# Cross-attention key, query and part of the value products moved onto the paired GEMM path, with the residual rows held in DRAM meanwhile

A Trainium2 kernel in Tile, reviewed for correctness before it was run.

## The reference

~~~python
import jax, jax.numpy as jnp
from jax import lax
import numpy as np
D_MODEL = 2048
BATCH = 1
SEQ = 256
DEPTH = 1
N_MEM = 256
RET_HEADS = 8
RET_QK_DIM = 128
RET_V_DIM = 256
D_RET_QK = RET_HEADS * RET_QK_DIM
D_RET_V = RET_HEADS * RET_V_DIM
RET_CHUNK = 128
RNN_WIDTH = D_MODEL
RNN_BLOCKS = 16
RNN_BLOCK = RNN_WIDTH // RNN_BLOCKS
RNN_CONV = 4
RG_C = 8.0
XA_HEADS = 4
XA_HEAD_DIM = D_MODEL // XA_HEADS
D_FF = 5632
FFN_CONV = 3
ROPE_BASE = 10000.0
NORM_EPS = 1e-6
GN_EPS = 1e-5
MAX_POS_OFFSET = 1024
kernel_name = "hybrid_retention_rglru_gated_merge"
def rmsnorm(x, w):
    xf = x.astype(jnp.float32)
    y = xf * lax.rsqrt(jnp.mean(xf * xf, axis=-1, keepdims=True) + NORM_EPS)
    return (y * w.astype(jnp.float32)).astype(x.dtype)
def rotary(x, positions):
    d = x.shape[-1]
    half = d // 2
    inv_freq = ROPE_BASE ** (-jnp.arange(0, half, dtype=jnp.float32) * 2.0 / d)
    ang = positions.astype(jnp.float32)[..., None] * inv_freq
    cos = jnp.cos(ang)[:, :, None, :].astype(x.dtype)
    sin = jnp.sin(ang)[:, :, None, :].astype(x.dtype)
    x1, x2 = x[..., :half], x[..., half:]
    return jnp.concatenate([x1 * cos - x2 * sin, x2 * cos + x1 * sin], axis=-1)
def causal_dwconv(x, w, bias):
    k, c = w.shape
    y = lax.conv_general_dilated(
        x, w[:, None, :].astype(x.dtype), window_strides=(1,), padding=((k - 1, 0),),
        dimension_numbers=("NWC", "WIO", "NWC"), feature_group_count=c)
    return y + bias.astype(x.dtype)
def chunkwise_retention(q, k, v):
    dtype = v.dtype
    q = q.astype(jnp.float32)
    k = k.astype(jnp.float32)
    v = v.astype(jnp.float32)
    b, s, h, dk = q.shape
    dv = v.shape[-1]
    n = RET_CHUNK
    c = s // n
    log_gamma = jnp.log1p(-(2.0 ** (-5.0 - jnp.arange(h, dtype=jnp.float32))))
    idx = jnp.arange(n, dtype=jnp.float32)
    rel = idx[:, None] - idx[None, :]
    causal = rel >= 0
    d_intra = jnp.where(causal[None], jnp.exp(log_gamma[:, None, None] * jnp.where(causal, rel, 0.0)[None]), 0.0)
    q_decay = jnp.exp(log_gamma[None, :] * (idx[:, None] + 1.0))
    k_decay = jnp.exp(log_gamma[None, :] * (n - 1.0 - idx[:, None]))
    chunk_decay = jnp.exp(log_gamma * n)
    qc = q.reshape(b, c, n, h, dk)
    kc = k.reshape(b, c, n, h, dk)
    vc = v.reshape(b, c, n, h, dv)
    scores = jnp.einsum("bcnhd,bcmhd->bchnm", qc, kc) * d_intra
    inner = jnp.einsum("bchnm,bcmhe->bcnhe", scores, vc)
    kv = jnp.einsum("bcmhd,bcmhe->bchde", kc * k_decay[None, None, :, :, None], vc)
    def step(state, kv_c):
        return state * chunk_decay[None, :, None, None] + kv_c, state
    init = jnp.zeros((b, h, dk, dv), jnp.float32)
    _, prev = lax.scan(step, init, jnp.moveaxis(kv, 1, 0))
    prev = jnp.moveaxis(prev, 0, 1)
    cross = jnp.einsum("bcnhd,bchde->bcnhe", qc * q_decay[None, None, :, :, None], prev)
    return (inner + cross).reshape(b, s, h, dv).astype(dtype)
def head_groupnorm(x, w):
    xf = x.astype(jnp.float32)
    mu = jnp.mean(xf, axis=-1, keepdims=True)
    xc = xf - mu
    var = jnp.mean(xc * xc, axis=-1, keepdims=True)
    y = xc * lax.rsqrt(var + GN_EPS) * w.astype(jnp.float32).reshape(x.shape[2], x.shape[3])
    return y.astype(x.dtype)
def rg_lru(xr, w_a, b_a, w_x, b_x, lam):
    b, s, w = xr.shape
    xb = xr.reshape(b, s, RNN_BLOCKS, RNN_BLOCK)
    gate_r = jax.nn.sigmoid(jnp.einsum("bsgi,gij->bsgj", xb, w_a).reshape(b, s, w) + b_a)
    gate_i = jax.nn.sigmoid(jnp.einsum("bsgi,gij->bsgj", xb, w_x).reshape(b, s, w) + b_x)
    log_a = -RG_C * gate_r.astype(jnp.float32) * jax.nn.softplus(-lam.astype(jnp.float32))
    a = jnp.exp(log_a)
    u = jnp.sqrt(-jnp.expm1(2.0 * log_a)) * (gate_i * xr).astype(jnp.float32)
    def combine(left, right):
        a_l, b_l = left
        a_r, b_r = right
        return a_l * a_r, a_r * b_l + b_r
    _, hseq = lax.associative_scan(combine, (a, u), axis=1)
    return hseq.astype(xr.dtype)
def memory_cross_attention(hn, mem_n, w_q, w_k, w_v, w_o):
    b, s, _ = hn.shape
    m = mem_n.shape[1]
    q = (hn @ w_q).reshape(b, s, XA_HEADS, XA_HEAD_DIM)
    k = (mem_n @ w_k).reshape(b, m, XA_HEADS, XA_HEAD_DIM)
    v = (mem_n @ w_v).reshape(b, m, XA_HEADS, XA_HEAD_DIM)
    logits = jnp.einsum("bshd,bmhd->bhsm", q, k).astype(jnp.float32) * (XA_HEAD_DIM ** -0.5)
    p = jax.nn.softmax(logits, axis=-1).astype(v.dtype)
    o = jnp.einsum("bhsm,bmhd->bshd", p, v).reshape(b, s, D_MODEL)
    return o @ w_o
def conv_gated_ffn(hn, w_up, conv_w, conv_b, w_down):
    up = causal_dwconv(hn @ w_up, conv_w, conv_b)
    gate, val = jnp.split(up, 2, axis=-1)
    return (jax.nn.silu(gate) * val) @ w_down
def setup_inputs(seed: int = 0) -> dict:
    key = jax.random.key(seed)
    ks = jax.random.split(key, 32)
    f32 = jnp.float32
    d_in = 2 * D_RET_QK + 2 * D_RET_V + 2 * RNN_WIDTH + 2 * D_MODEL
    def dense(k, shape, fan_in, scale=1.0):
        return jax.random.normal(k, shape, f32) * (scale * fan_in ** -0.5)
    def gain(k, shape):
        return 1.0 + 0.02 * jax.random.normal(k, shape, f32)
    def bias(k, shape):
        return 0.01 * jax.random.normal(k, shape, f32)
    u = jax.random.uniform(ks[10], (DEPTH, RNN_WIDTH), f32, 0.9, 0.999)
    start = jax.random.randint(ks[2], (BATCH, 1), 0, MAX_POS_OFFSET, dtype=jnp.int32)
    return {
        "x": jax.random.normal(ks[0], (BATCH, SEQ, D_MODEL), f32),
        "mem": jax.random.normal(ks[1], (BATCH, N_MEM, D_MODEL), f32),
        "positions": start + jnp.arange(SEQ, dtype=jnp.int32)[None, :],
        "norm_mix_w": gain(ks[3], (DEPTH, D_MODEL)),
        "w_in": dense(ks[4], (DEPTH, D_MODEL, d_in), D_MODEL),
        "ret_gn_w": gain(ks[5], (DEPTH, D_RET_V)),
        "rnn_conv_w": dense(ks[6], (DEPTH, RNN_CONV, RNN_WIDTH), RNN_CONV),
        "rnn_conv_b": bias(ks[7], (DEPTH, RNN_WIDTH)),
        "rg_w_a": dense(ks[8], (DEPTH, RNN_BLOCKS, RNN_BLOCK, RNN_BLOCK), RNN_BLOCK),
        "rg_b_a": bias(ks[9], (DEPTH, RNN_WIDTH)),
        "rg_w_x": dense(ks[11], (DEPTH, RNN_BLOCKS, RNN_BLOCK, RNN_BLOCK), RNN_BLOCK),
        "rg_b_x": bias(ks[12], (DEPTH, RNN_WIDTH)),
        "rg_lambda": jnp.log(u) - jnp.log1p(-u),
        "w_proj_ret": dense(ks[13], (DEPTH, D_RET_V, D_MODEL), D_RET_V),
        "w_proj_rnn": dense(ks[14], (DEPTH, RNN_WIDTH, D_MODEL), RNN_WIDTH),
        "w_mix_out": dense(ks[15], (DEPTH, D_MODEL, D_MODEL), D_MODEL, 0.5),
        "norm_xa_w": gain(ks[16], (DEPTH, D_MODEL)),
        "norm_mem_w": gain(ks[17], (DEPTH, D_MODEL)),
        "xa_w_q": dense(ks[18], (DEPTH, D_MODEL, D_MODEL), D_MODEL),
        "xa_w_k": dense(ks[19], (DEPTH, D_MODEL, D_MODEL), D_MODEL),
        "xa_w_v": dense(ks[20], (DEPTH, D_MODEL, D_MODEL), D_MODEL),
        "xa_w_o": dense(ks[21], (DEPTH, D_MODEL, D_MODEL), D_MODEL, 0.5),
        "norm_ffn_w": gain(ks[22], (DEPTH, D_MODEL)),
        "ffn_w_up": dense(ks[23], (DEPTH, D_MODEL, 2 * D_FF), D_MODEL),
        "ffn_conv_w": dense(ks[24], (DEPTH, FFN_CONV, 2 * D_FF), FFN_CONV),
        "ffn_conv_b": bias(ks[25], (DEPTH, 2 * D_FF)),
        "ffn_w_down": dense(ks[26], (DEPTH, D_FF, D_MODEL), D_FF, 0.5),
        "final_norm_w": gain(ks[27], (D_MODEL,)),
    }
def reference(x, mem, positions, norm_mix_w, w_in, ret_gn_w, rnn_conv_w, rnn_conv_b,
              rg_w_a, rg_b_a, rg_w_x, rg_b_x, rg_lambda, w_proj_ret, w_proj_rnn, w_mix_out,
              norm_xa_w, norm_mem_w, xa_w_q, xa_w_k, xa_w_v, xa_w_o,
              norm_ffn_w, ffn_w_up, ffn_conv_w, ffn_conv_b, ffn_w_down, final_norm_w):
    b, s, _ = x.shape
    sizes = [D_RET_QK, D_RET_QK, D_RET_V, D_RET_V, RNN_WIDTH, RNN_WIDTH, D_MODEL, D_MODEL]
    offsets = [int(o) for o in np.cumsum(sizes)[:-1]]
    h = x
    for l in range(DEPTH):
        hn = rmsnorm(h, norm_mix_w[l])
        q, k, v, g_ret, xr, yr, g_a, g_b = jnp.split(hn @ w_in[l], offsets, axis=-1)
        q = rotary(q.reshape(b, s, RET_HEADS, RET_QK_DIM), positions)
        k = rotary(k.reshape(b, s, RET_HEADS, RET_QK_DIM), positions) * (RET_QK_DIM ** -0.5)
        v = v.reshape(b, s, RET_HEADS, RET_V_DIM)
        ret = head_groupnorm(chunkwise_retention(q, k, v), ret_gn_w[l]).reshape(b, s, D_RET_V)
        ret_out = jax.nn.silu(g_ret) * ret
        xr = causal_dwconv(xr, rnn_conv_w[l], rnn_conv_b[l])
        hr = rg_lru(xr, rg_w_a[l], rg_b_a[l], rg_w_x[l], rg_b_x[l], rg_lambda[l])
        rnn_out = jax.nn.gelu(yr) * hr
        merged = (jax.nn.sigmoid(g_a) * (ret_out @ w_proj_ret[l])
                  + jax.nn.sigmoid(g_b) * (rnn_out @ w_proj_rnn[l]))
        h = h + merged @ w_mix_out[l]
        hn = rmsnorm(h, norm_xa_w[l])
        mem_n = rmsnorm(mem, norm_mem_w[l])
        h = h + memory_cross_attention(hn, mem_n, xa_w_q[l], xa_w_k[l], xa_w_v[l], xa_w_o[l])
        hn = rmsnorm(h, norm_ffn_w[l])
        h = h + conv_gated_ffn(hn, ffn_w_up[l], ffn_conv_w[l], ffn_conv_b[l], ffn_w_down[l])
    return rmsnorm(h, final_norm_w)
_drawn_inputs = setup_inputs
def setup_inputs(seed=0):
    import zlib
    import numpy as np
    out = dict(_drawn_inputs(seed))
    spreads = {}
    factors = {'norm_mix_w': 7.754,
     'ret_gn_w': 8.0,
     'rnn_conv_b': 8.0,
     'rg_b_a': 39.434,
     'rg_b_x': 29.796,
     'norm_xa_w': 8.0,
     'norm_mem_w': 8.0,
     'norm_ffn_w': 20.173,
     'ffn_conv_b': 40.672,
     'final_norm_w': 7.972}
    for name, (base, spread) in spreads.items():
        noise = np.random.default_rng([zlib.crc32(name.encode()), seed]).standard_normal(out[name].shape)
        drawn = base * np.exp(spread * noise) if base else spread * noise
        out[name] = __import__('jax').numpy.asarray(drawn.astype(out[name].dtype))
    for name, factor in factors.items():
        out[name] = (out[name] * factor).astype(out[name].dtype)
    return out
~~~

## The kernel before

This version passed the check below.

Parts that the change does not touch are left out, as marked.

~~~python
from contextlib import ExitStack, nullcontext
import numpy as np
import concourse.bass as bass
import concourse.tile as tile
from concourse import mybir
from concourse._compat import with_exitstack
F32 = mybir.dt.float32
F32R = mybir.dt.float32r
I32 = mybir.dt.int32
U16 = mybir.dt.uint16
AF = mybir.ActivationFunctionType
ALU = mybir.AluOpType
AX = mybir.AxisListType
P = 128
D = 2048
S = 256
NT = D // P
HEADS = 8
DK = 128
DV = 256
XH = 4
XD = D // XH
FF = 5632
NF = FF // P
BW = 512
KC = 4
KH = 2
RAW_BUFS = 3
PART_BUFS = 6
AHEAD = 2
WARM = 7
FREE = 300
RG_WAIT = 3
EPS = 1e-6
GN_EPS = 1e-5
FF_PARTS = [4, 4, 3]
EARLY = [2, 2, 4, 4, 4]
SEVEN = (2, 5)
SEVEN_O = (3, 5)
SEVEN_U = (4,)
SEVEN_V = (5,)
O_Q, O_K, O_V, O_G = 0, 1024, 2048, 4096
O_XR, O_YR, O_GA, O_GB = 6144, 8192, 10240, 12288
C_INVF, C_SIGN, C_DEC = 0, 1, 2
C_WIDTH = C_DEC + HEADS * S
def constants():
# ... lines 47 to 52 left out
    c[:, C_SIGN] = np.where(np.arange(P) < half, 1.0, -1.0)
    rel = np.arange(S, dtype=np.float64)[None, :] - np.arange(P, dtype=np.float64)[:, None]
    for h in range(HEADS):
        lg = np.log1p(-(2.0 ** (-5.0 - h)))
        dec = np.where(rel >= 0, np.exp(lg * np.maximum(rel, 0.0)), 0.0) * DK**-0.5
        c[:, C_DEC + h * S : C_DEC + (h + 1) * S] = dec
    return c
def both(w, c, seven=SEVEN, row=0, nk=NT, apart=BW):
    return w, row, nk, (c, c + apart, seven)
def weight_plan():
    plan = []
    for g in range(2):
        keys = [("w_in", 0, NT, c + g * BW) for c in (O_Q, O_K)]
        values = [("w_in", 0, NT, O_V + b * BW) for b in range(2)]
        plan += keys + [both("w_in", O_V + 1024, SEVEN_V)] if g else [keys[0], values[0], keys[1], values[1]]
        plan.append(both("w_in", O_G + g * 1024))
    for b in range(4):
        plan += [("w_in", 0, NT, c + b * BW) for c in (O_XR, O_YR)]
    plan += [("w_in", 0, NT, O_GB + b * BW) for b in range(2)] + [both("w_proj_rnn", 0)]
    plan += [both("w_in", O_GB + 1024), both("w_proj_rnn", 1024)]
    plan += [both(w, c + b * BW) for w, c in (("w_in", O_GA), ("w_proj_ret", 0)) for b in (0, 2)]
    plan += [("w_mix_out", 0, NT, b * BW) for b in range(4)]
    plan += [(w, 0, NT, b * BW) for b in range(4) for w in ("xa_w_k", "xa_w_q")]
    plan += [("xa_w_v", 0, NT, b * BW) for b in range(4)]
    plan += [both("xa_w_o", 0, SEVEN_O)] + [("xa_w_o", 0, NT, b * BW) for b in (2, 3)]
    for kind, *a in ff_plan():
        if kind == "down" and sum(a) < NF // 4:
            plan += [both("ffn_w_down", b * BW, SEVEN, a[0] * BW, 4 * a[1]) for b in (0, 2)]
        elif kind == "down":
            plan += [("ffn_w_down", a[0] * BW, 4 * a[1], b * BW) for b in range(4)]
        else:
            plan.append(both("ffn_w_up", a[0] * BW, SEVEN_U, apart=FF))
    return plan
def gate_up_at():
    return [w for w, *_ in weight_plan()].index("ffn_w_up")
def ff_plan():
    out, b0 = [], 0
    for nb_ in FF_PARTS:
        ups = [("up", b) for b in range(b0, b0 + nb_)]
# ... lines 92 to 96 left out
    return out + [("down",) + before]
def pieces(i, nk, c):
    sizes = EARLY if i < 2 else [KH] * (nk // KH) if isinstance(c, tuple) else [KC] * (nk // KC)
    return [(sum(sizes[:j]), n) for j, n in enumerate(sizes)]
def in_turn(products):
    return [c for o in products for c in o[:-1]] + [o[-1] for o in products]
def by_halves(products):
    return [c for part in (slice(0, 2), slice(2, 4)) for o in products for c in o[part]]
def weight_stream():
    out = [
        [(w, row + k * P, n, (*c[:2], k // KH in c[2]) if isinstance(c, tuple) else c) for k, n in pieces(i, nk, c)]
        for i, (w, row, nk, c) in enumerate(weight_plan())
    ]
    out[:2] = [[one for pair in zip(*out[:2]) for one in pair]]
    out[-4:-1] = [in_turn(out[-4:-1])]
    i = [c[0][0] for c in out].index("w_mix_out")
    out[i : i + 3] = [by_halves(out[i : i + 3])]
    return [one for chunks in out for one in chunks]
def chunk(inputs, name, row, n, c):
    if isinstance(c, tuple):
        a, b = (chunk(inputs, name, row, n, one) for one in c[:2])
        order = (b[:, 0], a[:, 0], b[:, 1], a[:, 1]) if c[2] else (a[:, 0], a[:, 1], b[:, 0], b[:, 1])
        return np.stack(order, axis=1)
    w = np.asarray(inputs[name])[0][row : row + n * P, c : c + BW].reshape(n, P, BW)
    return w.transpose(1, 0, 2)
def weights_in_order(inputs):
# ... lines 123 to 125 left out
def hybrid_layer(
    ctx: ExitStack,
    tc: tile.TileContext,
    x: bass.AP,
    mem: bass.AP,
    positions: bass.AP,
    rg_w_a: bass.AP,
    rg_w_x: bass.AP,
    final_norm_w: bass.AP,
    wall: bass.AP,
    consts: bass.AP,
    head: bass.AP,
    x_t: bass.AP,
    mem_t: bass.AP,
    by_feature: bass.AP,
    out: bass.AP,
):
    nc = tc.nc
    act, dve, pe, pool, sp = nc.scalar, nc.vector, nc.tensor, nc.gpsimd, nc.sync
    cp = ctx.enter_context(tc.tile_pool(name="cp", bufs=1))
    wp = ctx.enter_context(tc.tile_pool(name="wp", bufs=2))
    bp = ctx.enter_context(tc.tile_pool(name="bp", bufs=29))
    tp = ctx.enter_context(tc.tile_pool(name="tp", bufs=10))
    sp_ = ctx.enter_context(tc.tile_pool(name="sp", bufs=2))
    pm = ctx.enter_context(tc.tile_pool(name="pm", bufs=3, space=bass.MemoryType.PSUM))
    px = ctx.enter_context(tc.tile_pool(name="px", bufs=2, space=bass.MemoryType.PSUM))
    count = [0]
    def nm(s):
        count[0] += 1
        return f"{s}_{count[0]}"
    def big(shape, dt=F32, s="b"):
        return bp.tile(shape, dt, tag="big", name=nm(s))
    def tmp(s="t"):
        return tp.tile([P, 2, S], F32, tag="tmp", name=nm(s))
    def acc():
        return pm.tile([P, 2, BW], F32, tag="acc", name=nm("acc"))
    def small(shape=(P, 2, S)):
        return px.tile(list(shape), F32, tag="sm", name=nm("sm"))
    def load_rows(src, c, cs=slice(0, BW), t=None):
        if t is None:
            t = big([P, 2, BW], s="nat")
        rows = src[0].rearrange("(t p) d -> p t d", p=P)
        sp.dma_start(out=t[:, :, cs], in_=rows[:, :, c * BW + cs.start : c * BW + cs.stop])
        return t
    def load(out, in_, pin):
        i = sp.dma_start(out=out, in_=in_)
        if pin:
            tc.keep_in_program_order(i)
    def load_half(src, i):
        t = big([P, 2 * BW], s="nat")
        load(t, src[0, i // 2 * P : (i // 2 + 1) * P, i % 2 * 2 * BW : (i % 2 + 1) * 2 * BW], src is x)
        return t
    NF2 = 2 * NF
    pa = cp.tile([P, P], F32, name="pa")
    pb = cp.tile([P, 80], F32, name="pb")
    pf = cp.tile([P, 4, NF2], F32, name="pf")
    cid = cp.tile([P, C_DEC], F32, name="cid")
    invf = cid[:, C_INVF : C_INVF + 1]
    sign = cid[:, C_SIGN : C_SIGN + 1]
    ones = cp.tile([P, P], F32, name="ones")
    dve.memset(ones, 1.0)
    mhalf = cp.tile([P, 8], F32, name="mhalf")
    dve.memset(mhalf, -0.5)
    early = sp_.tile([P, 1], F32, tag="pt3", bufs=2, name="early")
    act.activation(early, ones[:, 0:1], AF.Identity, scale=ones[:, 1:2])
    warm = px.tile([P, 2, S], F32, tag="sm", name="warm")
    for _ in range(WARM):
        pe.matmul(warm[:, 0, 0:P], ones, ones, start=True, stop=True)
    def mm(*a, **k):
        tc.keep_in_program_order(pe.matmul(*a, **k))
    plan = weight_plan()
    stream = weight_stream()
    ahead, taken, gemms = [], [0], [0]
    xin = []
    def load_x(n):
# ... lines 201 to 206 left out
    behind = []
    in_order = {sum(len(pieces(i, a[2], a[3])) for i, a in enumerate(plan[: gate_up_at()])) + 5}
    def prefetch(n):
        while len(ahead) < n and taken[0] < len(stream):
            i = taken[0]
            name, row, nk, c = stream[i]
            taken[0] += 1
            if i == 0:
                both = wp.tile([P, KC, BW], F32, tag="raw", bufs=RAW_BUFS, name=nm("raw"))
                flat = both.rearrange("p k n -> p (k n)")[:, 0 : NT + KH * (S + BW)]
                cut = NT + S + BW
                for cs in (slice(0, cut), slice(cut, NT + KH * (S + BW))):
                    load(flat[:, cs], head[:, cs], True)
                both = flat[:, NT:].rearrange("p (k n) -> p k n", k=KH)
                scale0.append(flat[:, 0:NT])
                landed.append(flat[:, 0:1])
# ... lines 223 to 239 left out
            else:
                raw = wp.tile([P, KC, BW], F32, tag="raw", bufs=RAW_BUFS, name=nm("raw"))
# ... lines 242 to 278 left out
    def weight_parts(src, pieces_=None):
        n = src.shape[1]
        hi, lo = (wp.tile([P, KH, BW], F32R, tag=a, bufs=PART_BUFS, name=nm(a)) for a in ("hi", "lo"))
# ... lines 282 to 285 left out
    def split_first(src):
        hi, lo = (wp.tile([P, KH, BW], F32R, tag=a, bufs=PART_BUFS, name=nm(a)) for a in ("hi", "lo"))
# ... lines 288 to 303 left out
    pending, step = [], [0]
    def later(n, fn):
        pending.append((step[0] + n + 1, fn))
    def chunks(nk, w, row, c):
        i = gemms[0]
        assert plan[i] == (w, row, nk, c), (i, w, row, nk, c)
# ... lines 310 to 325 left out
    def products_n(o, sx, hi, lo, tt, start, stop):
# ... lines 327 to 332 left out
        yield
    def steps_n(w, row, st, nk, col):
        a = acc()
        first = gemms[0] == 0
        for k0, n, parts in chunks(nk, w, row, col):
            def tile_(tt, kk):
                k = k0 + kk
                hi, lo = parts[kk]
                return products_n(a[:, tt, :], st[k // 2][:, k % 2, :], hi, lo, tt, k == 0, k == nk - 1)
            if first and k0 == 0:
                for kk in range(n):
                    for _ in zip(*(tile_(tt, kk) for tt in range(2))):
                        pass
            else:
                for tt in range(2):
                    for kk in range(n):
                        for _ in tile_(tt, kk):
                            pass
                    if tt == 0 and isinstance(st, Pairs):
                        st[min(NT, k0 + 3 * n) // 2 - 1]
            yield a
    def gemm_n(*args):
        return ended(steps_n(*args))
    token_sums = {}
    def sums_of(t, src=None, scale=None):
        if id(t) in token_sums:
            return token_sums[id(t)][1]
        if src is None:
            src = big([P, 2, S], s="g")
            dve.tensor_tensor(
                out=src, in0=t[:, :, 0:S].bitcast(F32), in1=t[:, :, S:BW].bitcast(F32), op=ALU.add
            )
        o = big([P, 2, 4, P], F32R, s="ts")
        s = tmp("tq").rearrange("p a (b n) -> p (a b) n", b=2)
        a = src.rearrange("p j (i n) -> p (j i) n", i=2)
        dve.tensor_tensor(out=s[:, 0:2], in0=a[:, 0:2], in1=a[:, 1::2], op=ALU.subtract)
        dve.tensor_tensor(out=s[:, 2], in0=s[:, 1], in1=a[:, 0], op=ALU.subtract)
        dve.tensor_tensor(out=s[:, 3], in0=a[:, 2], in1=s[:, 2], op=ALU.add)
        if scale is None:
            act.copy(o[:, 0], s)
            dve.tensor_tensor(out=o[:, 1], in0=s, in1=o[:, 0].bitcast(F32), op=ALU.subtract)
        else:
            act.mul(o[:, 0], s, scale)
            dve.scalar_tensor_tensor(
                out=o[:, 1], in0=s, scalar=scale, in1=o[:, 0].bitcast(F32), op0=ALU.mult, op1=ALU.subtract
            )
        token_sums[id(t)] = (t, o)
        return o
    def with_sums(out, seven, src, scale=None):
        t = split_pair(src, scale)
        if len(out) in seven:
            sums_of(t, src, scale)
        out.append(t)
    def steps_pair(w, row, st, nk, c1, c2, seven=SEVEN):
        last = max(seven)
        banks, begun = {}, set()
        banks["p2"], banks["p4"] = (lambda a: (a[:, 0, :], a[:, 1, :]))(acc())
        banks["x3"], banks["n"] = (small((P, BW)) for _ in range(2))
        def rows_of(name, left, right, end):
            o = banks[name]
            for i, (a, b) in enumerate(((0, 0), (1, 0), (0, 1))):
                mm(o, left[a], right[b], start=name not in begun, stop=end and i == 2, skip_group_check=True)
                begun.add(name)
        o1 = o2 = None
        for k0, n, parts in chunks(nk, w, row, (c1, c2, seven)):
            k2 = k0 // KH
            for i in seven:
                if k2 < i <= k2 + 3 and (not isinstance(st, list) or i < len(st)):
                    sums_of(st[i])
            t = st[k2]
            own = [
                [(t[:, j, i * P : (i + 1) * P], t[:, j, S + i * P : S + (i + 1) * P]) for j in range(2)]
                for i in range(2)
            ]
            if k2 in seven:
                if "p1" not in banks:
                    for a, b in (("p1", "p6"), ("p7", "x5")):
                        two = acc()
                        banks[a], banks[b] = two[:, 0, :], two[:, 1, :]
                ts = sums_of(t)
                s3, s1, s2, s4 = ((ts[:, 0, i, :], ts[:, 1, i, :]) for i in range(4))
# ... lines 414 to 416 left out
                if k2 == last:
                    o1, o2 = (big([P, 2, BW], s="o") for _ in range(2))
                    with tc.high_priority(FREE):
                        act.copy(o1[:, 0, :], banks["p1"])
                        for o, a, b, op in (
# ... lines 422 to 427 left out
            else:
                end = k0 + n == nk
                for b, names in enumerate((("p2", "p4"), ("x3", "n"))):
                    for tt, name in enumerate(names):
                        for j in range(KH):
                            rows_of(name, own[tt][j], parts[b * KH + j], end and j == KH - 1)
            yield o1, o2
        with tc.high_priority(FREE):
            for o, a in ((o1[:, 0, :], "p2"), (o1[:, 1, :], "p4"), (o2[:, 0, :], "x3"), (o2[:, 1, :], "n")):
                dve.tensor_tensor(out=o, in0=o, in1=banks[a], op=ALU.add)
    def pair(*args):
        return ended(steps_pair(*args))
    def product(o, l, r, start, stop):
        for i, (a, b) in enumerate(((l[0], r[0]), (l[0], r[1]), (l[1], r[0]))):
            mm(o, a, b, start=start and i == 0, stop=stop and i == 2, skip_group_check=True)
    def halves(t, j, cs=slice(0, S)):
        return t[:, j, cs], t[:, j, S + cs.start : S + cs.stop]
    def by_dma(rows, then, wait=1, pin=False):
        planes = big([P, 2, 2, BW], U16, s="pl")
        turned_ = big([P, 2, 4, S], U16, s="pt")
        words = rows.bitcast(U16).rearrange("p t (n h) -> p t h n", h=2)
        for tt in range(2):
            with tc.high_priority(FREE):
                act.copy(planes[:, tt], words[:, tt])
            turning = sp.dma_start_transpose(
                out=turned_.rearrange("p h f s -> p (h f) s")[:, :, tt * P : (tt + 1) * P],
                in_=planes[:, tt].rearrange("p h n -> p (h n)"),
# ... lines 455 to 457 left out
        def join():
# ... lines 459 to 463 left out
            then(f)
        later(wait, join)
    def turned_rows(a, r, then, wait=1, urgent=True):
        rows = big([P, 2, BW], s="rows")
        with tc.high_priority(FREE) if urgent else nullcontext():
            for tt in range(2):
                if r is None:
                    dve.tensor_copy(rows[:, tt, :], a[:, tt, :])
                else:
                    dve.tensor_scalar_mul(rows[:, tt, :], a[:, tt, :], r[:, tt : tt + 1])
        by_dma(rows, then, wait)
    def split_pair(src, scale=None):
        t = big([P, 2, BW], F32R, s="s")
        if scale is None:
# ... lines 478 to 485 left out
        return t
    def split_rows(a, r):
        hi, lo = (big([P, 2, BW], F32R, s="v") for _ in range(2))
        for tt in range(2):
# ... lines 490 to 507 left out
    half_rs0 = cp.tile([P, 2], F32, name="half_rs0")
# ... lines 509 to 518 left out
    def sums():
        return sp_.tile([P, 2, 4], F32, tag="ss0", name=nm("ss"))
    def rstd_rows(ss):
        var = sp_.tile([P, 2], F32, tag="var", name=nm("var"))
# ... lines 523 to 525 left out
    def rsqrt_small(ap, n, scale, eps):
        v = sp_.tile([P, n], F32, tag="rv", bufs=4, name=nm("rv"))
        dve.tensor_scalar(out=v, in0=ap, scalar1=scale, scalar2=eps, op0=ALU.mult, op1=ALU.add)
        o = sp_.tile([P, n], F32, tag="ro", bufs=5, name=nm("ro"))
# ... lines 530 to 562 left out
    cos = cp.tile([P, S], F32, name="cos")
    sin = cp.tile([P, S], F32, name="sin")
    TWO_PI = 2.0 * np.pi
# ... lines 566 to 568 left out
    MAGIC = 12582912.0
# ... lines 570 to 602 left out
    def retain(g, qr, kr, vs, dec, gates):
        stats = sp_.tile([P, 8, 2], F32, tag="mv", name=nm("mv"))
        raws = []
        def scores(hh):
# ... lines 607 to 611 left out
            pr_ = tp.tile([P, 384], F32, tag="pret", bufs=2, name=nm("pret"))
            dve.tensor_tensor(out=pr_[:, 0:S], in0=sc[:, 0:S], in1=dec[:, hh, :], op=ALU.mult)
            dve.tensor_tensor(out=pr_[:, S:384], in0=sc[:, S:384], in1=dec[:, hh, 0:P], op=ALU.mult)
            phi, plo = (tp.tile([P, 384], F32R, tag="tmp", name=nm("ps")) for _ in range(2))
            act.copy(phi, pr_)
            dve.tensor_tensor(out=plo, in0=pr_, in1=phi.bitcast(F32), op=ALU.subtract)
            later(0, lambda: values(hh, phi, plo))
        def values(hh, phi, plo):
            vc = slice((hh % 2) * DV, (hh % 2 + 1) * DV)
            v0, v1 = ([t[:, tt, vc] for t in vs[hh // 2]] for tt in range(2))
            p0, p1, p2 = ([t[:, c * P : (c + 1) * P] for t in (phi, plo)] for c in range(3))
            ro = small()
# ... lines 624 to 626 left out
            bn = sp_.tile([P, 2, 6], F32, tag="bn", name=nm("bn"))
# ... lines 628 to 635 left out
        def normalise():
            rstd = rsqrt_small(stats[:, :, 1], 8, 1.0, GN_EPS).rearrange("p (h t) -> p h t", t=2)
            for tt in range(2):
                dve.tensor_scalar_mul(rstd[:, :, tt], rstd[:, :, tt], rs0[:, tt : tt + 1])
            for hh in range(4):
                for tt in range(2):
# ... lines 642 to 647 left out
            def two_heads(i):
                rows = big([P, 2, BW], s="rows")
                for hh in (2 * i, 2 * i + 1):
                    for tt in range(2):
                        c = (hh % 2) * DV
                        act.mul(rows[:, tt, c : c + DV], raws[hh][:, tt, :], rstd[:, hh, tt : tt + 1])
                by_dma(rows, words.append, 4)
            for i in range(2):
                later(i, lambda i=i: two_heads(i))
        for hh in range(4):
            later(hh, lambda hh=hh: scores(hh))
    for g in range(2):
        dec = big([P, 4, S], s="dec")
        vs, turned = [], ([], [])
        for b, o in enumerate((O_Q, O_K)):
            def rotate_both(f, o=turned[b]):
                o.append(rotated(f[:, 0:2, :]))
                later(0, lambda: o.append(rotated(f[:, 2:4, :])))
            a = gemm_n("w_in", 0, xs, NT, o + g * BW) if g + b else q0
            turned_rows(a, rs0, rotate_both, 2 - b if g + b else 3, g + b > 0)
            if b == 1:
                sp.dma_start(
                    out=dec,
                    in_=consts[:, C_DEC + g * 4 * S : C_DEC + (g + 1) * 4 * S].rearrange("p (h s) -> p h s", s=S),
                )
            if g == 0:
                v = gemm_n("w_in", 0, xs, NT, O_V + b * BW) if b else ended(v_steps)
                vs.append(split_rows(v, rs0))
        if g == 1:
            vs += [split_rows(v, rs0) for v in pair("w_in", 0, xs, NT, O_V + 1024, O_V + 1024 + BW, SEVEN_V)]
        qr, kr = turned
        gates = []
        c = O_G + g * 1024
        for a in pair("w_in", 0, xs, NT, c, c + BW):
            t = big([P, 2, BW], s="gate")
            for tt in range(2):
                act.activation(t[:, tt, :], a[:, tt, :], AF.Tanh, scale=half_rs0[:, tt : tt + 1])
            dve.scalar_tensor_tensor(out=a, in0=t, scalar=1.0, in1=a, op0=ALU.add, op1=ALU.mult)
            gates.append(a)
        retain(g, qr, kr, vs, dec, gates)
    token_sums.clear()
    lam = pb[:, 0:16]
    def sm16(s):
        return cp.tile([P, 16], F32, name=s)
    lt = tmp("lt")
# ... lines 693 to 713 left out
    def parts_of(src, copy, minus):
        hi, lo = (big(list(src.shape), F32R, s="rp") for _ in range(2))
        copy(hi, src)
        minus.tensor_tensor(out=lo, in0=src, in1=hi.bitcast(F32), op=ALU.subtract)
        return hi, lo
    def recur(b, wparts, xparts, xr, pr, aa, tt_, ti):
        for j in (2 * pr, 2 * pr + 1):
            t = 4 * b + j
            c1 = slice(t, t + 1)
            gp = small()
            for i in range(2):
# ... lines 725 to 727 left out
            tr = tp.tile([P, S], F32, tag="tr", bufs=2, name=nm("tr"))
            with tc.high_priority(FREE):
                act.activation(tr, gp[:, 0, :], AF.Tanh, scale=0.5, bias=half_ba[:, c1])
                act.activation(ti[:, j, :], gp[:, 1, :], AF.Tanh, scale=0.5, bias=half_bx[:, c1])
            act.activation(aa[:, j, :], tr, AF.Exp, scale=neg_half_c[:, c1], bias=neg_half_c[:, c1])
            act.activation(tt_[:, j, :], tr, AF.Tanh, scale=half_c[:, c1], bias=half_c[:, c1])
        cs = slice(2 * pr, 2 * pr + 2)
        a2 = tmp("a2")
# ... lines 736 to 750 left out
    for b in range(4):
# ... lines 752 to 756 left out
        def conv_x(f, b=b, xr=xr, wparts=wparts):
# ... lines 758 to 767 left out
            three, xparts = [], parts_of(xr[0], act.copy, dve)
            def both(pr):
                if pr == 0:
                    three.extend(big([P, 4, S], s=n) for n in ("aa", "tt", "ti"))
                recur(b, wparts, xparts, xr[0], pr, *three)
            for pr in range(2):
                later(RG_WAIT + pr, lambda pr=pr: both(pr))
        def gelu_y(f, xr=xr):
            for pr in range(2):
# ... lines 777 to 783 left out
            for pr in range(2):
# ... lines 785 to 787 left out
                rnn.append(split_pair(o, 0.5))
        turned_rows(gemm_n("w_in", 0, xs, NT, O_XR + b * BW), rs0, conv_x)
        turned_rows(gemm_n("w_in", 0, xs, NT, O_YR + b * BW), rs0, gelu_y, 6)
    def tanh_rows(t, a):
        for tt in range(2):
# ... lines 793 to 801 left out
    for b in range(2):
        ts.append(tanh_rows(big([P, 2, BW], s="sig"), gemm_n("w_in", 0, xs, NT, O_GB + b * BW)))
        if b == 0:
            for i, k2 in enumerate(SEVEN):
                later(1 + 2 * i, lambda k2=k2: sums_of(rnn[k2]))
    for b in (0, 2):
        if b:
            ts = [tanh_rows(a, a) for a in pair("w_in", 0, xs, NT, O_GB + b * BW, O_GB + (b + 1) * BW)]
        for t, z in zip(ts, pair("w_proj_rnn", 0, rnn, NT, b * BW, (b + 1) * BW)):
            gated(t, z)
            mb.append(z)
    for h in range(HEADS):
        later(4 + h, lambda h=h: split_head(h))
    ts = []
    for b in (0, 2):
        ts += [tanh_rows(a, a) for a in pair("w_in", 0, xs, NT, O_GA + b * BW, O_GA + (b + 1) * BW)]
    for b in (0, 2):
        for i, m in enumerate(pair("w_proj_ret", 0, ret, NT, b * BW, (b + 1) * BW)):
            gated(ts[b + i], m)
            dve.tensor_add(m, m, mb[b + i])
            by_dma(m, turn_merged, 1 + (b + i == 3))
    hrow = [load_rows(x, c) for c in range(4)]
    mnat = [load_half(mem, i) for i in range(4)]
    ms = Pairs(mem_t, p_mem, 3)
    def residual(w, st, out, wcol, steps=None):
        ss = sums()
        products = [steps_n(w, 0, st, NT, b * BW) for b in range(4)]
        sources = []
        for b in range(4):
            if steps:
                steps(b)
                if b == 0:
                    for one in products[:3]:
                        for _ in range(2):
                            next(one)
            elif b == 0:
                sources += pair(w, 0, st, NT, 0, BW, SEVEN_O)
            h = hrow[b]
            dve.tensor_add(h, h, sources.pop(0) if sources else ended(products[b]))
            by_dma(h, lambda f, b=b: turn(f, b, out, wcol), 1 + (b == 1), b == 3 and steps is None)
            if b < 2:
                later(2 + b, lambda h=h, b=b: squares(h, ss, b))
            else:
                squares(h, ss, b)
        return ss
    def turn(f, b, out, wcol):
        for pr in range(2):
            out.append(split_cols(f[:, 2 * pr : 2 * pr + 2, :], lambda j: wcol(4 * b + 2 * pr + j)))
    def squares(y, ss, i):
        for tt in range(2):
            square(y[:, tt, :], ss[:, tt, i : i + 1])
    def square(y, o):
        junk = tp.tile([P, BW], F32, tag="tmp", name=nm("junk"))
        act.activation(junk[:, 0 : y.shape[1]], y, AF.Square, accum_out=o)
    rsms = []
    def memory_steps(b):
        if b == 0:
            ss = sums()[:, :, 0:2]
            for c in range(4):
                later(5 + c, lambda c=c: sum_squares(mnat[c], ss, c))
            later(9, lambda: rsms.append(rstd_rows(ss)))
        if b == 2:
            ms.load(2)
            for k2 in range(4):
                later(2 + k2, lambda k2=k2: ms[k2])
    h1s = []
    ss1 = residual("w_mix_out", merged, h1s, p_xa, memory_steps)
    lscale = sp_.tile([P, 2], F32, tag="ls", name="lscale")
    dve.tensor_scalar_mul(lscale, rstd_rows(ss1), float(XD**-0.5))
    pTs, probs = [], []
    def softmax(b, q, k):
        lg = small()
        for tt in range(2):
            for i in range(4):
                product(
                    lg[:, tt, :], halves(q[i // 2], i % 2, slice(tt * P, (tt + 1) * P)),
                    halves(k[i // 2], i % 2), i == 0, i == 3,
                )
        mx, nb, sm, rsm = (sp_.tile([P, 2], F32, tag=f"sx{i}", name=nm("sx")) for i in range(4))
        dve.tensor_reduce(out=mx, in_=lg, axis=AX.X, op=ALU.max)
        dve.scalar_tensor_tensor(out=nb, in0=mx, scalar=-1.0, in1=lscale, op0=ALU.mult, op1=ALU.mult)
        if b % 2 == 0:
            probs.append(big([P, 2, BW], s="prob"))
        pr_ = probs[-1][:, :, (b % 2) * S : (b % 2 + 1) * S]
        for tt in range(2):
            c1 = slice(tt, tt + 1)
            act.activation(
                pr_[:, tt, :], lg[:, tt, :], AF.Exp, scale=lscale[:, c1], bias=nb[:, c1], accum_out=sm[:, c1]
            )
        dve.reciprocal(rsm, sm)
        for tt in range(2):
            dve.tensor_scalar_mul(pr_[:, tt, :], pr_[:, tt, :], rsm[:, tt : tt + 1])
        if b % 2 == 1:
            by_dma(probs[-1], lambda f: pTs.extend(f[:, 2 * i : 2 * i + 2, :] for i in range(2)))
    def split_block(f, out, seven=()):
        for pr in range(2):
            with_sums(out, seven, f[:, 2 * pr : 2 * pr + 2, :])
        return out
    def key_query(b):
        ks = []
        turned_rows(gemm_n("xa_w_k", 0, ms, NT, b * BW), rsms[0], lambda f: split_block(f, ks))
        def query(f):
            qs = split_block(f, [])
            later(1, lambda: softmax(b, qs, ks))
        turned_rows(gemm_n("xa_w_q", 0, h1s, NT, b * BW), None, query)
    for b in range(XH):
        key_query(b)
    osp = []
    def attend(b, v):
        phi, plo = (tp.tile([P, 2, S], F32R, tag="tmp", name=nm("ps")) for _ in range(2))
        act.copy(phi, pTs[b])
        dve.tensor_tensor(out=plo, in0=pTs[b], in1=phi.bitcast(F32), op=ALU.subtract)
        a = acc()
        for tt in range(2):
            cs = slice(tt * P, (tt + 1) * P)
            for kt in range(2):
                product(
                    a[:, tt, :], (phi[:, kt, cs], plo[:, kt, cs]), [t[:, kt, :] for t in v], kt == 0, kt == 1
                )
        turned_rows(a, None, lambda f: split_block(f, osp, SEVEN_O))
    for b in range(XH):
        v = split_rows(gemm_n("xa_w_v", 0, ms, NT, b * BW), rsms[0])
        later(1, lambda b=b, v=v: attend(b, v))
    h2s = []
    ss2 = residual("xa_w_o", osp, h2s, p_ffn)
    rs2 = rstd_rows(ss2)
    def conv(z, t0, dst):
        for j in range(z.shape[1]):
            t = t0 + j
            y = dst[:, j, :]
            act.activation(y, z[:, j, :], AF.Identity, scale=pf[:, 2, t : t + 1], bias=pf[:, 3, t : t + 1])
            for s in range(1, 3):
                dve.scalar_tensor_tensor(
                    out=y[:, s:S], in0=z[:, j, 0 : S - s], scalar=pf[:, 2 - s, t : t + 1], in1=y[:, s:S],
                    op0=ALU.mult, op1=ALU.add,
                )
    def gate_up(gt, vl, hid, seven):
        for pr in range(2):
            cs = slice(2 * pr, 2 * pr + 2)
# ... lines 941 to 943 left out
            dve.tensor_tensor(out=o, in0=o, in1=vl[:, cs, :], op=ALU.mult)
            with_sums(hid, seven, o, 0.5)
    class Hidden:
        def __init__(self, hid, b0):
# ... lines 948 to 950 left out
    def down(b0, hid, n):
        for b in (0, 2):
            for i, z in enumerate(pair("ffn_w_down", b0 * BW, hid, n, b * BW, (b + 1) * BW)):
                dve.tensor_add(hrow[b + i], hrow[b + i], z)
    def down_final(b0, hid, n):
        steps = [steps_n("ffn_w_down", b0 * BW, hid, n, b * BW) for b in range(3)]
        for st in steps:
            for _ in range(n // KC - 1):
                next(st)
        for b, st in enumerate(steps):
            h = hrow[b]
            dve.tensor_add(h, h, ended(st))
            finish(b)
        last_down(b0, hid, n, 3)
    def last_down(b0, hid, n, b):
        h = hrow[b]
        half = sp_.tile([P, 1], F32, tag="half", bufs=1, name="half")
        dve.memset(half, 0.5)
# ... lines 969 to 975 left out
        for tt in range(2):
            last = big([P, BW + 1], s="last")
            before = sp_.tile([P, 1], F32, tag="pt3", bufs=2, name=nm("pt3"))
            if tt == 0:
                total(accs[0][:, 0, :], tt, slice(0, BW))
            for c in range(2):
# ... lines 982 to 987 left out
                junk = tp.tile([P, S + 1], F32, tag="tr", bufs=2, name=nm("junk"))
# ... lines 989 to 997 left out
            r = sp_.tile([P, 1], F32, tag="ro", bufs=5, name=nm("ro"))
            pool.tensor_tensor(out=r, in0=ss3[:, tt, 4:5], in1=mhalf[:, 0:1], op=ALU.pow)
            scaled = wp.tile([P, 4, BW], F32, tag="raw", bufs=RAW_BUFS, name=nm("out"))
            whole = scaled.rearrange("p c n -> p (c n)")
            for a in (0, S):
                dve.tensor_scalar_mul(scaled[:, 0, a : a + S], hrow[0][:, tt, a : a + S], r)
            act.mul(scaled[:, 1, :], hrow[1][:, tt, :], r)
            dve.tensor_scalar_mul(scaled[:, 2, :], hrow[2][:, tt, :], r)
            act.mul(scaled[:, 3, 0:S], last[:, 0:S], r)
            dve.scalar_tensor_tensor(
                out=scaled[:, 3, S:BW], in0=last[:, S:BW], scalar=r, in1=wfin[1][:, 1, S:BW],
                op0=ALU.mult, op1=ALU.mult,
            )
            for cs in (slice(0, S), slice(S, 2 * BW), slice(2 * BW, D)):
                sp.dma_start(out=out[0, tt * P : (tt + 1) * P, cs], in_=whole[:, cs])
    ss3 = sp_.tile([P, 2, 5], F32, tag="ss3", bufs=1, name="ss3")
    def finish(b):
        for tt in range(2):
            y = hrow[b][:, tt, :]
            square(y, ss3[:, tt, b : b + 1])
            dve.tensor_tensor(out=y, in0=y, in1=wfin[b // 2][:, b % 2, :], op=ALU.mult)
    def up(b, hid, seven):
        gt, vl = (big([P, 4, S], s=a) for a in ("fg", "fv"))
        def value(f):
            conv(f, NF + 4 * b, vl)
            gate_up(gt, vl, hid, seven)
        two = pair("ffn_w_up", 0, h2s, NT, b * BW, FF + b * BW, SEVEN_U)
        for a, then, wait in zip(two, (lambda f: conv(f, 4 * b, gt), value), (1, 3)):
            with tc.high_priority(FREE):
                for tt in range(2):
                    act.mul(a[:, tt, :], a[:, tt, :], rs2[:, tt : tt + 1])
            by_dma(a, then, wait)
    hid = {}
    for kind, b, *n in ff_plan():
        if kind == "up":
            b0 = max(one[1] for one in ff_plan() if one[0] == "down" and one[1] <= b)
            seven = tuple(i - 2 * (b - b0) for i in SEVEN) if b0 < sum(FF_PARTS[:2]) else ()
            up(b, hid.setdefault(b, []), seven)
        else:
            final = b + n[0] == NF // 4
            if final:
                wfin = []
                for i in range(2):
                    t = big([P, 2, BW], s="wf")
                    sp.dma_start(
                        out=t.rearrange("p a n -> p (a n)"),
                        in_=final_norm_w[i * 1024 : (i + 1) * 1024].partition_broadcast(P),
# ... lines 1045 to 1047 left out
_INS = ["x", "mem", "positions", "rg_w_a", "rg_w_x", "final_norm_w"]
_BY_FEATURE = [
# ... lines 1050 to 1052 left out
def kernel(**inputs):
# ... lines 1054 to 1059 left out
    given["consts"] = constants()
    given["head"] = None
    for name in ("x", "mem"):
        by_feature = given[name][0].T.reshape(NT, P, S)
# ... lines 1064 to 1070 left out
    for name, a in given.items():
        arrays[f"in_{name}"] = a
        args.append(
            nc.dram_tensor(f"in_{name}", a.shape, mybir.dt.from_np(a.dtype), kind="ExternalInput").ap()
        )
    args.append(nc.dram_tensor("out_0", (1, S, D), F32, kind="ExternalOutput").ap())
    with tile.TileContext(nc) as tc:
        hybrid_layer(tc, *args)
    res = run_bass_kernel_spmd(nc, [arrays], core_ids=[0])
    return res.results[0]["out_0"]
~~~

## The change

The cross-attention projections for keys and queries, and the first two value blocks, now run through the two-column paired product that replaces eight block products by seven on selected chunks. The four residual row tiles are written to a DRAM pool after the first residual and read back before the output projection, which frees SBUF slots for the longer-lived queries and keys. Softmax is issued directly between pairs instead of from delayed callbacks, because a pair occupies all of PSUM. The choice of seven-product chunks is now read from the weight plan, so callers no longer repeat it.

~~~diff
--- before.py
+++ after.py
@@ -71,10 +71,10 @@
     plan += [("w_in", 0, NT, O_GB + b * BW) for b in range(2)] + [both("w_proj_rnn", 0)]
     plan += [both("w_in", O_GB + 1024), both("w_proj_rnn", 1024)]
     plan += [both(w, c + b * BW) for w, c in (("w_in", O_GA), ("w_proj_ret", 0)) for b in (0, 2)]
     plan += [("w_mix_out", 0, NT, b * BW) for b in range(4)]
-    plan += [(w, 0, NT, b * BW) for b in range(4) for w in ("xa_w_k", "xa_w_q")]
-    plan += [("xa_w_v", 0, NT, b * BW) for b in range(4)]
+    plan += [both(w, b * BW) for w, b in (("xa_w_k", 0), ("xa_w_q", 0), ("xa_w_q", 2), ("xa_w_k", 2))]
+    plan += [both("xa_w_v", 0)] + [("xa_w_v", 0, NT, b * BW) for b in (2, 3)]
     plan += [both("xa_w_o", 0, SEVEN_O)] + [("xa_w_o", 0, NT, b * BW) for b in (2, 3)]
     for kind, *a in ff_plan():
         if kind == "down" and sum(a) < NF // 4:
             plan += [both("ffn_w_down", b * BW, SEVEN, a[0] * BW, 4 * a[1]) for b in (0, 2)]
@@ -147,8 +147,9 @@
     bp = ctx.enter_context(tc.tile_pool(name="bp", bufs=29))
     tp = ctx.enter_context(tc.tile_pool(name="tp", bufs=10))
     sp_ = ctx.enter_context(tc.tile_pool(name="sp", bufs=2))
     pm = ctx.enter_context(tc.tile_pool(name="pm", bufs=3, space=bass.MemoryType.PSUM))
+    home = ctx.enter_context(tc.tile_pool(name="home", bufs=4, space=bass.MemoryType.DRAM))
     px = ctx.enter_context(tc.tile_pool(name="px", bufs=2, space=bass.MemoryType.PSUM))
     count = [0]
     def nm(s):
         count[0] += 1
@@ -382,9 +383,10 @@
         t = split_pair(src, scale)
         if len(out) in seven:
             sums_of(t, src, scale)
         out.append(t)
-    def steps_pair(w, row, st, nk, c1, c2, seven=SEVEN):
+    def steps_pair(w, row, st, nk, c1, c2):
+        seven = plan[gemms[0]][3][2]
         last = max(seven)
         banks, begun = {}, set()
         banks["p2"], banks["p4"] = (lambda a: (a[:, 0, :], a[:, 1, :]))(acc())
         banks["x3"], banks["n"] = (small((P, BW)) for _ in range(2))
@@ -673,9 +675,9 @@
             if g == 0:
                 v = gemm_n("w_in", 0, xs, NT, O_V + b * BW) if b else ended(v_steps)
                 vs.append(split_rows(v, rs0))
         if g == 1:
-            vs += [split_rows(v, rs0) for v in pair("w_in", 0, xs, NT, O_V + 1024, O_V + 1024 + BW, SEVEN_V)]
+            vs += [split_rows(v, rs0) for v in pair("w_in", 0, xs, NT, O_V + 1024, O_V + 1024 + BW)]
         qr, kr = turned
         gates = []
         c = O_G + g * 1024
         for a in pair("w_in", 0, xs, NT, c, c + BW):
@@ -834,9 +836,9 @@
                     for one in products[:3]:
                         for _ in range(2):
                             next(one)
             elif b == 0:
-                sources += pair(w, 0, st, NT, 0, BW, SEVEN_O)
+                sources += pair(w, 0, st, NT, 0, BW)
             h = hrow[b]
             dve.tensor_add(h, h, sources.pop(0) if sources else ended(products[b]))
             by_dma(h, lambda f, b=b: turn(f, b, out, wcol), 1 + (b == 1), b == 3 and steps is None)
             if b < 2:
@@ -863,10 +865,16 @@
         if b == 2:
             ms.load(2)
             for k2 in range(4):
                 later(2 + k2, lambda k2=k2: ms[k2])
-    h1s = []
+    h1s, parked = [], []
+    def park(h):
+        t = home.tile([P, 2, BW], F32, tag="home", name=nm("home"))
+        sp.dma_start(out=t, in_=h)
+        parked.append(t)
     ss1 = residual("w_mix_out", merged, h1s, p_xa, memory_steps)
+    for h in hrow:
+        park(h)
     lscale = sp_.tile([P, 2], F32, tag="ls", name="lscale")
     dve.tensor_scalar_mul(lscale, rstd_rows(ss1), float(XD**-0.5))
     pTs, probs = [], []
     def softmax(b, q, k):
@@ -896,17 +904,20 @@
     def split_block(f, out, seven=()):
         for pr in range(2):
             with_sums(out, seven, f[:, 2 * pr : 2 * pr + 2, :])
         return out
-    def key_query(b):
-        ks = []
-        turned_rows(gemm_n("xa_w_k", 0, ms, NT, b * BW), rsms[0], lambda f: split_block(f, ks))
-        def query(f):
-            qs = split_block(f, [])
-            later(1, lambda: softmax(b, qs, ks))
-        turned_rows(gemm_n("xa_w_q", 0, h1s, NT, b * BW), None, query)
-    for b in range(XH):
-        key_query(b)
+    keys, queries = {}, {}
+    def turned_pair(w, st, b, r, out):
+        for i, a in enumerate(pair(w, 0, st, NT, b * BW, (b + 1) * BW)):
+            if r is not None:
+                with tc.high_priority(FREE):
+                    for tt in range(2):
+                        act.mul(a[:, tt, :], a[:, tt, :], r[:, tt : tt + 1])
+            o = out[b + i] = []
+            by_dma(a, lambda f, o=o: split_block(f, o), 1 + i)
+    def attention(b):
+        for i in (b, b + 1):
+            softmax(i, queries[i], keys[i])
     osp = []
     def attend(b, v):
         phi, plo = (tp.tile([P, 2, S], F32R, tag="tmp", name=nm("ps")) for _ in range(2))
         act.copy(phi, pTs[b])
@@ -918,11 +929,25 @@
                 product(
                     a[:, tt, :], (phi[:, kt, cs], plo[:, kt, cs]), [t[:, kt, :] for t in v], kt == 0, kt == 1
                 )
         turned_rows(a, None, lambda f: split_block(f, osp, SEVEN_O))
-    for b in range(XH):
+    turned_pair("xa_w_k", ms, 0, rsms[0], keys)
+    token_sums.clear()
+    turned_pair("xa_w_q", h1s, 0, None, queries)
+    turned_pair("xa_w_q", h1s, 2, None, queries)
+    attention(0)
+    turned_pair("xa_w_k", ms, 2, rsms[0], keys)
+    for b, a in enumerate(pair("xa_w_v", 0, ms, NT, 0, BW)):
+        v = split_rows(a, rsms[0])
+        later(b, lambda b=b, v=v: attend(b, v))
+    attention(2)
+    for b in (2, 3):
         v = split_rows(gemm_n("xa_w_v", 0, ms, NT, b * BW), rsms[0])
         later(1, lambda b=b, v=v: attend(b, v))
+    for b in range(4):
+        t = big([P, 2, BW], s="nat")
+        sp.dma_start(out=t, in_=parked[b])
+        hrow[b] = t
     h2s = []
     ss2 = residual("xa_w_o", osp, h2s, p_ffn)
     rs2 = rstd_rows(ss2)
     def conv(z, t0, dst):
@@ -1020,9 +1045,9 @@
         gt, vl = (big([P, 4, S], s=a) for a in ("fg", "fv"))
         def value(f):
             conv(f, NF + 4 * b, vl)
             gate_up(gt, vl, hid, seven)
-        two = pair("ffn_w_up", 0, h2s, NT, b * BW, FF + b * BW, SEVEN_U)
+        two = pair("ffn_w_up", 0, h2s, NT, b * BW, FF + b * BW)
         for a, then, wait in zip(two, (lambda f: conv(f, 4 * b, gt), value), (1, 3)):
             with tc.high_priority(FREE):
                 for tt in range(2):
                     act.mul(a[:, tt, :], a[:, tt, :], rs2[:, tt : tt + 1])
~~~

## The check

The check is the build for the chip, then a run in the instruction-level simulator with its race detector on. The run must end, and the outputs must be finite and agree with the reference within bounds. The ways it can end:

A. it passes
B. a data race: two accesses to the same memory (SBUF, PSUM or DRAM) that nothing orders, a PSUM bank conflict among them
C. a semaphore race: a wait that different increments can meet, or an increment or clear that is not ordered with a wait and can change what the wait sees
D. deadlock or hang: instructions wait on each other for ever, whether the build finds the cycle, the simulator stops, or the run times out
E. NaN or inf turns up in an output or on the way
F. wrong values: finite, but they differ from the reference by more than the check allows
G. a read of memory that was never written or still holds another tile's data, or an access out of bounds
H. the build refuses the kernel: no space, an operand or instruction that the hardware rules do not allow, or a check of the builder such as low-precision accumulation
I. the chip stops the program with an error

## The review, before the run

**Plan against calls.** The new plan order is k(0), q(0), q(2), k(2), the v pair, v2, v3. The `turned_pair`, `pair` and `gemm_n` calls follow the same order. `seven = plan[gemms[0]][3][2]` runs at the generator's first step. No earlier product is unfinished at that point, so it reads the pair's own entry. The host packs weights from that same tuple. All other callers get their former `seven`.

**Delayed callbacks.** The callback counts fit a step of one chunk: eight per pair, four per plain product.
- `rsms[0]` is now evaluated before the first key pair rather than after a product. It is appended by `later(9, ...)` at the start of `w_mix_out`, which has sixteen chunks, so it exists.
- The last `h1s` block joins two steps into the key pair, before any query product.
- Queries 0 and 1 join two and three steps into the second query pair, and `attention(0)` follows that pair.
- Keys 2 and 3 join during the value pair, before `attention(2)`.
- `pTs[0:2]` arrive during the k(2) pair.
- With s the step after the value pair, `attend(0)` and `attend(1)` run at s+1 and s+2 and join at s+3 and s+4. `attend(2)` joins near s+8. The order of `osp` is kept, and `attend(3)` is timed as before.

**`ms` read first by a pair.** At k2=2 the pair asks for `st[5]` only if `st` is not a list or already holds it. The old `steps_n` asked ahead without that test, through `st[min(NT, k0 + 3 * n) // 2 - 1]`, which is `st[5]` at k0=0. The hidden class must already cope.

**PSUM.** `pm` holds three two-bank tiles and `px` two one-bank tiles, eight banks in all. A pair takes all of them. No callback inside the new pairs allocates PSUM, since they only join and split. `attention` takes its `small()` tiles between pairs, when x3 and n have had their last reader. `attend(0)` and `attend(1)` fall in the plain v2 product, which needs one accumulator. `attend(3)` in the `xa_w_o` pair is unchanged, and `SEVEN_O` starts at 3.

**Slots of `big` (29), the place deserving least trust.** The peak is in the second query pair:
- `ms` 8, `h1s` 8, keys 4, `h1s` sums 2 and two turned tiles give 24 at the start.
- Joining queries 0 and 1 turns the two turned tiles into four split tiles, giving 26, with a transient 27 while `f` lives.
- `o1` and `o2` at chunk 5 give 28.

That fits. Without `token_sums.clear()` after the first key pair, the two `ms` sums would be kept for k(2) and the count would be 30. Without parking it would be 32. After this pair `h1s` and its sums die. The value pair peaks near 21 and `attention(2)` near 24. The reload of four rows comes when about eleven others are live. The hidden `join` and `split_pair` bodies could add a temporary, and only one slot is spare.

**DRAM round trip.** `park` takes a `home` tile of its own for each of the four rows, so none is reused. Each tile is fully written by `sp.dma_start(out=t, in_=h)` and fully read by `in_=parked[b]`, with equal shapes. Tile orders the read after the write, and holds the old SBUF slot until the outgoing DMA has read it. The in-place adds into `hrow` precede the park. `hrow[b] = t` is set before the second residual and the FFN use the rows.

**Cached sums.** `token_sums` keeps the tile in its value, so an id cannot be reused while its entry lives. After the clear, sums are rebuilt from the hi and lo parts.

**Numerics.** Keys are scaled by `act.mul` on rows before splitting, and `lscale` still carries the query scale. With gains near 8 the logits have a spread of tens. The split products and two seven-product chunks of eight add error at the fp32 rounding level, so softmax moves by far less than a percent. The same method already serves `w_in` and the FFN.

**Others.** The `sx` tags have two buffers for two back-to-back softmaxes. `act.mul` and `by_dma` on pair outputs repeat the pattern in `up`.

Chances: A 86, B 1, C 1, D 6, E 1, F 2, G 1, H 2, I 0.

Forecast: A.

## The result

The version passed the check. It also gave the right result on a Trainium2 chip.

## An earlier try

An earlier version of this change deadlocked:

~~~text
DeadlockException: Deadlock detected!
Tile o_1577_8447 (needed by I-8449, InstTensorTensor from kernel.py::429) is waiting for a slot of tag 'big' of pool 'bp' (bufs=29); all of that tag's slots are held by o_1576_8446, s_1307_7109, s_1308_7114, s_1334_7246, s_1335_7251, s_1337_7258, s_1350_7313, s_1357_7354, s_1359_7362, s_1360_7367, s_1366_7406, s_1404_7567, s_1405_7572, s_1428_7668, s_1434_7707, s_1445_7759, s_1451_7798, s_1477_7942, s_1478_7945, s_1490_7993, s_1491_7996, s_1545_8287, s_1546_8290, s_1555_8329, s_1556_8332, ts_1396_7499, ts_1436_7714, ts_1469_7874, ts_1485_7960.
Tile raw_1636_8757 (needed by I-8758, InstDMACopy from kernel.py::172) is waiting for a slot of tag 'raw' of pool 'wp' (bufs=3); all of that tag's slots are held by raw_1608_8623, raw_1617_8669, raw_1626_8715.
Tile sm_1592_8541 (needed by I-8542, InstMatmult from kernel.py::196) is waiting for a slot of tag 'sm' of pool 'px' (bufs=2); all of that tag's slots are held by sm_1528_8202, sm_1529_8203.
[cut]
~~~

From that version to this one:

~~~diff
--- before.py
+++ after.py
@@ -66,19 +66,19 @@
         values = [("w_in", 0, NT, O_V + b * BW) for b in range(2)]
         plan += keys + [both("w_in", O_V + 1024, SEVEN_V)] if g else [keys[0], values[0], keys[1], values[1]]
         plan.append(both("w_in", O_G + g * 1024))
     for b in range(4):
         plan += [("w_in", 0, NT, c + b * BW) for c in (O_XR, O_YR)]
     plan += [("w_in", 0, NT, O_GB + b * BW) for b in range(2)] + [both("w_proj_rnn", 0)]
     plan += [both("w_in", O_GB + 1024), both("w_proj_rnn", 1024)]
     plan += [both(w, c + b * BW) for w, c in (("w_in", O_GA), ("w_proj_ret", 0)) for b in (0, 2)]
     plan += [("w_mix_out", 0, NT, b * BW) for b in range(4)]
-    plan += [both(w, b * BW) for b in (0, 2) for w in ("xa_w_k", "xa_w_q")]
+    plan += [both(w, b * BW) for w, b in (("xa_w_k", 0), ("xa_w_q", 0), ("xa_w_q", 2), ("xa_w_k", 2))]
     plan += [both("xa_w_v", 0)] + [("xa_w_v", 0, NT, b * BW) for b in (2, 3)]
     plan += [both("xa_w_o", 0, SEVEN_O)] + [("xa_w_o", 0, NT, b * BW) for b in (2, 3)]
     for kind, *a in ff_plan():
         if kind == "down" and sum(a) < NF // 4:
             plan += [both("ffn_w_down", b * BW, SEVEN, a[0] * BW, 4 * a[1]) for b in (0, 2)]
         elif kind == "down":
             plan += [("ffn_w_down", a[0] * BW, 4 * a[1], b * BW) for b in range(4)]
         else:
             plan.append(both("ffn_w_up", a[0] * BW, SEVEN_U, apart=FF))
@@ -924,23 +924,24 @@
         dve.tensor_tensor(out=plo, in0=pTs[b], in1=phi.bitcast(F32), op=ALU.subtract)
         a = acc()
         for tt in range(2):
             cs = slice(tt * P, (tt + 1) * P)
             for kt in range(2):
                 product(
                     a[:, tt, :], (phi[:, kt, cs], plo[:, kt, cs]), [t[:, kt, :] for t in v], kt == 0, kt == 1
                 )
         turned_rows(a, None, lambda f: split_block(f, osp, SEVEN_O))
-    for b in (0, 2):
-        turned_pair("xa_w_k", ms, b, rsms[0], keys)
-        if b:
-            attention(0)
-        turned_pair("xa_w_q", h1s, b, None, queries)
+    turned_pair("xa_w_k", ms, 0, rsms[0], keys)
+    token_sums.clear()
+    turned_pair("xa_w_q", h1s, 0, None, queries)
+    turned_pair("xa_w_q", h1s, 2, None, queries)
+    attention(0)
+    turned_pair("xa_w_k", ms, 2, rsms[0], keys)
     for b, a in enumerate(pair("xa_w_v", 0, ms, NT, 0, BW)):
         v = split_rows(a, rsms[0])
         later(b, lambda b=b, v=v: attend(b, v))
     attention(2)
     for b in (2, 3):
         v = split_rows(gemm_n("xa_w_v", 0, ms, NT, b * BW), rsms[0])
         later(1, lambda b=b, v=v: attend(b, v))
     for b in range(4):
         t = big([P, 2, BW], s="nat")
~~~

## Which parts matter

Each of these was run through the same check:

- the change without its part at lines 922 to 1024 (from `for b in range(XH):`) of the kernel before: was refused by the build ("AssertionError: (30, 'xa_w_v', 0, 16, 0) /   line 356, in gemm_n: return ended(steps_n(*args)) /   line 324, in ended: for a in steps:")

## Why

**Slots of `big`.** This is the riskiest place, and the earlier try decides most of it. That version already had the parking. It ran the order k(0), q(0), k(2), q(2) and did not clear the cached sums.

Its message lists 29 holders: 24 `s` tiles, four `ts` tiles and one `o`. The printed code gives the same total in the second key pair:
- Eight tiles belong to `ms`, eight to `h1s`, four to keys 0 and 1, and four to queries 0 and 1.
- Two sums belong to `ms` and two to `h1s`.
- `o1` is the 29th, and `o2` would be the 30th.

**The circle in code order.**
- The holders `ms`, `h1s`, the first keys and queries and the sums are all written before the pair, or by callbacks inside it.
- At the last seven-product chunk the pair asks for `o1, o2 = (big([P, 2, BW], s="o") for _ in range(2))`, and `o2` finds no slot.
- `attention(0)` comes after the pair in that version. It would release keys and queries 0 and 1, but its `small()` needs an `sm` slot. The only two are held by `sm_1528_8202` and `sm_1529_8203`, the pair's x3 and n.
- Those two banks fall free only after the closing adds into `o2`.
- `h1s` waits for q(2), which is later still. The `raw` waiter fits a prefetch stalled behind the same pair.

**What the new order changes.** In the second query pair the count is `ms` 8, `h1s` 8, keys 4, queries 4, `h1s` sums 2, `o1` and `o2`. That is 28 of 29. `token_sums.clear()` removes the `ms` sums from this count. A cached tile lives until its last use, so a cache hit in k(2) would carry those sums across both query pairs. After the clear, k(2) rebuilds them and the value pair reuses the rebuilt ones.

Putting the two query pairs side by side lets the `h1s` sums serve both and end there. By the count, the new order without the clear needs 30. That version was not run, nor was the old order with a clear. Parking removes four row tiles, and without it the count is 32 (not run).

**PSUM.** From its first to its last seven-product chunk a pair holds all of `pm` and `px`, and it keeps both `px` tiles to its end. The matmuls of `mm` are kept in program order, so a callback inside a pair that needed a `small()` would wait for a bank that the pair frees only at its end. The new code calls `attention(0)` directly between two pairs and `attention(2)` after the value pair, before a plain product. The `attend` callbacks for values 0 and 1 are queued after the value pair, so they fire within the plain product that follows.

**Plan and calls.** `assert plan[i] == (w, row, nk, c)` ties each product to its weights. The run with lines 922 to 1024 left out shows the guard at work. The calls to the new pairs were missing, and the first `xa_w_v` product met entry 30, the `xa_w_k` pair. That run says nothing about slots. Because `seven` is now read from the plan itself, the assertion no longer checks it independently.

**Round trip.** `home` has four tiles, one for each parked row. The store `sp.dma_start(out=t, in_=h)` and the load `sp.dma_start(out=t, in_=parked[b])` share a tracked tile, so the load waits for the store. The check's race detector raised nothing.

**Not settled.** The numerical margin is not printed. The bodies of `join`, `split_pair` and `Pairs` are left out, so 28 counts the long-lived tiles only. Temporaries may push against the limit briefly, but the build found no deadlock over slots and the simulated run ended.

## On a chip

The parked rows are written to and read from DRAM on one issuing engine, and the Trainium skill's page "DMA: Bandwidth & Descriptors" says that sharing a queue or engine does not order a read after a write; only the completion semaphore does. Nothing shown says how far the simulator models such a late write. The chip run reported gave the right result, which covers that run.

## The review in hindsight

The forecast was right, and the deciding step was the slot count: "`o1` and `o2` at chunk 5 give 28", with the addition that without the clear "the count would be 30". The earlier try supports this way of counting. Its 29 holders, named `s`, `ts` and `o`, fit the kinds the review listed (`ms`, `h1s`, keys, queries, sums, outputs), and the next tile wanted was the 30th.

The rule that a pair occupies all of PSUM, so that `attention` must stand outside a pair, also agrees with the `sm` waiter in the message.

One small gap: the list of temporaries leaves out the `src` tile that `sums_of` takes from `big` when sums are rebuilt. It did no harm, because the second query pair finds its sums in the cache and builds none. The figures "near 21" and "near 24" for later places are not confirmed by any run shown.

## What to carry to other kernels

When a plain product becomes one that occupies every PSUM bank, recount the SBUF slots at its fullest chunk, including its own outputs. Consumers queued behind it that need a PSUM bank cannot free their inputs until it gives one back. Treat a cache of derived tiles as a lifetime: a later hit keeps the slot held through everything between, and clearing the cache trades a rebuild for that slot. Order neighbouring products so that those sharing an operand stand together, which lets the operand and its derived tiles die early.
